# A change to a kernel

A Trainium2 kernel in raw Bass. Each change is traced through the code before it is run; then its result is given, and at the end why.

## The inputs

From the reference program:

~~~python
D_MODEL = 1024
BATCH = 1
SEQ = 256
DEPTH = 4
CHUNK = 64
N_MIXERS = 3
EPS = 1e-6
DSA_HEADS = 16
DSA_HEAD_DIM = D_MODEL // DSA_HEADS
IDX_HEADS = 8
IDX_DIM = 64
TOPK_MAX = 256
Q_BLOCK = CHUNK
DSA_IN = 3 * D_MODEL + IDX_HEADS * IDX_DIM + IDX_DIM + IDX_HEADS
NEG_INF = -1e30
RWKV_HEAD = 64
RWKV_HEADS = D_MODEL // RWKV_HEAD
LORA_DECAY = 64
LORA_A = 64
LORA_GATE = 128
GN_EPS = 64e-5
S5_GROUP = 16
S5_GROUPS = D_MODEL // S5_GROUP
S5_STATE = 64
DT_MIN = 1e-3
DT_MAX = 1e-1
D_FF = 2816
CONV_W = 3
N_A = (DEPTH + 2) // 3
N_B = (DEPTH + 1) // 3
N_C = DEPTH // 3
kernel_name = 'hybrid_dsa_rwkv7_s5_convffn'
~~~

The reference program's inputs, by name, type and shape:

~~~text
x: float32 [1, 256, 1024]
norm_mix: float32 [4, 1024]
norm_ffn: float32 [4, 1024]
dsa_w_in: float32 [2, 1024, 3656]
dsa_q_norm: float32 [2, 64]
dsa_k_norm: float32 [2, 64]
dsa_kidx_norm: float32 [2, 64]
dsa_w_out: float32 [2, 1024, 1024]
rwkv_mu: float32 [1, 6, 1024]
rwkv_w_rkv: float32 [1, 3, 1024, 1024]
rwkv_w0: float32 [1, 1024]
rwkv_w1: float32 [1, 1024, 64]
rwkv_w2: float32 [1, 64, 1024]
rwkv_a0: float32 [1, 1024]
rwkv_a1: float32 [1, 1024, 64]
rwkv_a2: float32 [1, 64, 1024]
rwkv_g1: float32 [1, 1024, 128]
rwkv_g2: float32 [1, 128, 1024]
rwkv_k_k: float32 [1, 1024]
rwkv_k_a: float32 [1, 1024]
rwkv_r_k: float32 [1, 16, 64]
rwkv_ln_g: float32 [1, 1024]
rwkv_ln_b: float32 [1, 1024]
rwkv_w_out: float32 [1, 1024, 1024]
s5_a_re: float32 [1, 64, 64]
s5_a_im: float32 [1, 64, 64]
s5_log_step: float32 [1, 64]
s5_b_re: float32 [1, 64, 64, 16]
s5_b_im: float32 [1, 64, 64, 16]
s5_c_re: float32 [1, 64, 16, 64]
s5_c_im: float32 [1, 64, 16, 64]
s5_d: float32 [1, 1024]
s5_w_glu: float32 [1, 1024, 2048]
s5_b_glu: float32 [1, 2048]
ffn_w_up: float32 [4, 1024, 5632]
ffn_conv_w: float32 [4, 3, 5632]
ffn_conv_b: float32 [4, 5632]
ffn_w_down: float32 [4, 2816, 1024]
~~~

## The kernel

This version passes the check below. Parts that the changes do not touch are left out, as marked.

~~~python
from contextlib import ExitStack
import numpy as np
import concourse.bass as bass
from concourse import mybir
ALU = mybir.AluOpType
# ... lines 6 to 11 stand in the diff
DEPTH = 4
DC = D // P
TT = T // P
HALF = 64
# ... lines 16 to 18 left out
IDX_HEADS = 8
TOPK = T // 4
Q_BLOCK = 64
F = 2816
FC = F // P
MASKED = -1e30
# ... lines 25 to 31 stand in the diff
UNITS = 4
S5_L = 8
# ... lines 34 to 37 left out
PAR = {}
# ... lines 39 to 44 left out
    PAR[_name] = (_n, _rows)
    _n += _rows
PAR_ROWS = _n
PAR_BLOCKS = -(-PAR_ROWS // P)
class Marks:
    def __init__(self, sem):
        self.sem, self.n = sem, 0
# ... lines 52 to 54 left out
        return self.n
class Plan:
# ... lines 57 to 67 stand in the diff
        self.tiles.append(key)
        self.tile[key] = (n, slot, self.slot_dmas[slot])
    def fill(self, key, bank):
        self.fills[bank] += 1
# ... lines 72 to 83 stand in the diff
        plan.next = 0
        if kind == 0:
            simple([(L, s, i) for s in "qkv" for i in range(4)])
# ... lines 87 to 89 left out
        elif kind == 1:
            simple([(L, s, i) for s in "rkv" for i in range(4)])
            simple([(L, "lora1", 0)], 3)
            plan.weights((L, "lora2", 0), 3)
            for s in "wag":
# ... lines 95 to 113 stand in the diff
    plan = make_plan(layers)
    ctx = ExitStack()
    with ctx:
        sems = {}
        def sem(*name):
            if name not in sems:
                sems[name] = ctx.enter_context(nc.semaphore("_".join(str(x) for x in name)))
            return sems[name]
# ... lines 122 to 128 stand in the diff
        mean_all = sb("mean_all", P)
        mean_head = sb("mean_head", P)
        sum_head = sb("sum_head", P)
        rstd = sb("rstd", T)
# ... lines 133 to 138 left out
        causal = sb("causal", P)
        swap = sb("swap", P)
        sign = sb("sign", 1)
# ... lines 142 to 166 stand in the diff
            earlier = [x for x in layers if x < L and (name in mlp_names or x % 3 == 0)]
# ... lines 168 to 174 stand in the diff
        for L in layers:
            if L % 3 == 0:
# ... lines 177 to 198 left out
            for j in range(FC // 2):
                freed[(L, "up", 2 * j)] = (("taps_done", L), 4 * j + 2)
                freed[(L, "up", 2 * j + 1)] = (("taps_done", L), 4 * j + 4)
# ... lines 202 to 217 stand in the diff
                act.activation(sq[:, 2 * m:2 * m + 2, :], xT[:, 2 * m:2 * m + 2, :],
                               ACT.Square).then_inc(sem("squares"), 1)
# ... lines 220 to 225 left out
        def norm_root(act, n):
            act.wait_ge(sem("mean_square"), n + 1)
            act.activation(rstd[:, :], banks[7][:, 0:T], ACT.Sqrt, bias=eps[:, 0:1]).then_inc(sem("root"), 1)
        def norm_scale(dve, n, gain, L):
# ... lines 230 to 238 stand in the diff
            eng.wait_ge(sem("h_ready"), DC * n + c + 1)
        def project(pe, key, rhs, ready=None):
            w = landed(pe, key)
# ... lines 242 to 248 left out
            mm.then_inc(sem("bank_full", plan.bank[key][0]), 1)
        def project_tokens(pe, key, lhs):
            w = landed(pe, key)
            wait_free(pe, key)
            for b in range(TT):
                for k in range(DC):
# ... lines 255 to 275 stand in the diff
        def rows(w, c0, k0=0, kn=DC, cn=TILE):
            v = w.rearrange("(k p) n -> p k n", p=P)
            cols = slice(c0, c0 + cn) if isinstance(c0, int) else bass.ds(c0, cn)
            return v[:, k0:k0 + kn, cols]
        def send_plain(sp, key, w, c0):
            send(sp, key, lambda dst: [(dst, rows(w, c0))])
        def send_dsa(sp, L):
# ... lines 283 to 289 left out
            send(sp, (L, "s", 0), lambda dst: [(dst[:, :, 0:HALF], rows(w, c, cn=HALF)),
                                               (dst[:, :, HALF:P], rows(w, c, cn=HALF)),
# ... lines 292 to 420 stand in the diff
        kiT = work[:, 3, 1024:1280]
        ki_sq = work[:, 3, 1280:1536]
# ... lines 423 to 427 left out
        bias = [work[:, 6, 512:640], work[:, 6, 768:1024]]
# ... lines 429 to 451 left out
        def dsa_pe(pe, L):
# ... lines 453 to 472 left out
            bank = bank_of(key)
# ... lines 474 to 479 left out
            mm.then_inc(sem("bank_full", plan.bank[key][0]), 1)
            pe.wait_ge(sem("ki_raw"), 2 + since("ki_raw", L))
            pe.matmul(banks[6][:, 0:T], mean_head[:, :], ki_sq, start=True, stop=True).then_inc(sem("ki_mean"), 1)
            def scores(u):
# ... lines 484 to 486 left out
                for i in range(HG):
                    bank = banks[2 * (u % 2) + i // 2]
# ... lines 489 to 515 left out
                    pe.wait_ge(sem("o_scaled"), u - 1 + since("o_scaled", L))
# ... lines 517 to 522 left out
                mm.then_inc(sem("o_full"), 1)
# ... lines 524 to 530 left out
            pe.wait_ge(sem("o_scaled"), NU + since("o_scaled", L))
# ... lines 532 to 535 left out
                mm.then_inc(sem("ot_full"), 1)
            pe.wait_ge(sem("ot_copied"), 4 + since("ot_copied", L))
            for m in range(4):
                project(pe, (L, "o", m), oT)
        def dsa_act(act, L):
# ... lines 541 to 562 left out
                               ACT.Copy).then_inc(sem("v_ready"), 1)
# ... lines 564 to 586 left out
                    act.wait_ge(sem("o_full"), u - 1 + since("o_full", L))
# ... lines 588 to 590 left out
            for u in range(NU):
# ... lines 592 to 595 left out
                for i in range(HG):
                    r = slice(i * nk * P, (i + 1) * nk * P)
                    n, m = u * HG + i, u * HG + order(0, i)
                    act.activation(prob[:, u % 2, r], att[:, u % 2, r], ACT.Exp, bias=neg_max[:, n:n + 1],
                                   scale=HALF ** -0.5, accum_out=row_sum[:, m:m + 1]).then_inc(sem("exp_done"), 1)
# ... lines 601 to 604 left out
                act.wait_ge(sem("ot_full"), qt + 1 + since("ot_full", L))
# ... lines 606 to 608 left out
                                   ACT.Copy).then_inc(sem("ot_copied"), 1)
        dsa_step = Marks(sem("dsa_step"))
        def dsa_dve(dve, L):
            j = L // 3
            step = dsa_step
            def then(ins):
                dve.wait_ge(step.sem, step.mark(ins))
            for i in range(8):
# ... lines 617 to 620 left out
                pair = x[:, 2 * m:2 * m + 2, :].rearrange("p a b -> p (a b)")
# ... lines 622 to 640 left out
            def scale_values(u):
                qt, h0, _ = unit(u)
                dve.wait_ge(sem("o_full"), u + 1 + since("o_full", L))
# ... lines 644 to 646 left out
                dve.tensor_tensor(o, banks[6 + u % 2][:, 0:HG * HALF].rearrange("p (h d) -> p h d", h=HG),
                                  recip[:, r].unsqueeze(2).to_broadcast([P, HG, HALF]),
                                  ALU.mult).then_inc(sem("o_scaled"), 1)
            for u in range(NU):
                qt, h0, nk = unit(u)
                dve.wait_ge(sem("att_full"), u + 1 + since("att_full", L))
                if u >= 2:
                    dve.wait_ge(sem("exp_done"), HG * (u - 1) + since("exp_done", L))
# ... lines 655 to 661 left out
                dve.wait_ge(sem("att_masked"), 2 * (u + 1) + since("att_masked", L))
# ... lines 663 to 665 left out
                dve.tensor_scalar(neg_max[:, r], row_max[:, r], -HALF ** -0.5, None,
                                  ALU.mult).then_inc(sem("neg_max"), 1)
# ... lines 668 to 674 stand in the diff
        rT, bonus, gT, y0T = (slot_view(i, DC, T) for i in (4, 5, 6, 7))
        dh = slot_view(8, DC, T)
        mixed = [slot_view(i, DC, T) for i in (9, 10, 11)]
# ... lines 678 to 682 left out
        GROUP = 5888
        SHARED = 8 * 2048 + 2 * GROUP
        def group(par_, first, n):
            base = 8 * 2048 + par_ * GROUP + first
# ... lines 687 to 719 left out
        def rwkv_pe(pe, L):
# ... lines 721 to 727 left out
            bank = bank_of(key)
# ... lines 729 to 733 left out
            mm.then_inc(sem("bank_full", plan.bank[key][0]), 1)
# ... lines 735 to 744 left out
                    mm.then_inc(sem("bank_full", plan.bank[key][0]), 1)
# ... lines 746 to 760 left out
            def natural(hp):
                X, Y, _ = bank3(hp)
# ... lines 763 to 770 left out
            def products(hp, h):
                X, Y, Z = bank3(hp)
# ... lines 773 to 796 left out
                def step(hp):
                    p = hp % 2
                    pe.wait_ge(*((sem("base_done"), hp + 1) if l == 0 else (sem("tt_done"), level(l - 1, hp))))
                    for u in range(UNITS):
                        mm = pe.matmul(bank3(hp)[0][:, unit_cols(u)], MM[p][:, 1, u, :], Tm[p][:, unit_cols(u)],
                                       start=True, stop=True)
                    mm.then_inc(sem("z_full"), 1)
                return step
            def t_product(l):
                def step(hp):
                    p = hp % 2
                    _, Y, Z = bank3(hp)
                    pe.wait_ge(sem("z_done"), level(l, hp))
                    for u in range(UNITS):
                        c = unit_cols(u)
                        mm = pe.matmul(Y[:, c], Zm[p][:, c], TmT[p][:, c], start=True, stop=True)
                    if l < NLEV - 1:
                        for u in range(UNITS):
                            c = unit_cols(u)
                            mm = pe.matmul(Z[:, c], TmT[p][:, c], Zm[p][:, c], start=True, stop=True)
                    mm.then_inc(sem("t_full"), 1)
# ... lines 818 to 828 left out
            def outputs(hp):
                p = hp % 2
                X, Y, _ = bank3(hp)
# ... lines 832 to 839 left out
            def transitions(hp):
                p = hp % 2
                Z, Q = bank3(hp)[2], banks[6 + p]
# ... lines 843 to 968 left out
        def rwkv_dve(dve, L):
            step = Marks(sem("rwkv_step"))
            n = norm_index(L, 0)
            def then(ins):
                dve.wait_ge(step.sem, step.mark(ins))
# ... lines 974 to 997 left out
            dve.wait_ge(sem("bank_full", plan.bank[(L, "lora1", 0)][0]), plan.bank[(L, "lora1", 0)][1])
# ... lines 999 to 1109 left out
            for q in range(4):
                pair = slice(2 * q, 2 * q + 2)
                dve.wait_ge(sem("y_mean"), q + 1)
                dve.tensor_tensor(yc[:, pair, :], y0T[:, pair, :], banks[6][:, :].rearrange("p (a b) -> p a b", a=2),
                                  ALU.subtract).then_inc(sem("centred"), 1)
# ... lines 1115 to 1117 left out
                for c in (2 * q, 2 * q + 1):
                    dve.tensor_scalar(yc[:, c, :], yc[:, c, :], col("rwkv_ln_g", c), col("rwkv_ln_b", c), ALU.mult,
                                      ALU.add).then_inc(step.sem, 1)
                    step.n += 1
# ... lines 1122 to 1128 stand in the diff
        tok = flat[0:S5_N, 16384:24576]
        h_tok = tok.rearrange("p (g s c) -> p g s c", g=S5_G, s=S5_L)
# ... lines 1131 to 1152 left out
        TURNS, ANGLE, CO_ARG, DEN, B_RE, B_IM, TMP = 4, 5, 6, 7, 8, 9, 10
        U_RE, U_IM, GROW = 12, 20, 28
# ... lines 1155 to 1161 stand in the diff
                for half, part in enumerate((re, im)):
                    r = half_rows(half)
                    pool.dma_start(b_raw[r, v], A[f"s5_b_{part}"][0].rearrange("g p c -> p g c")).then_inc(sem("s5_in"), 16)
                    pool.dma_start(c_rows[:, v, :, half * HALF:(half + 1) * HALF],
                                   A[f"s5_c_{part}"][0].rearrange("(b g) c p -> (g c) b p", g=DC)).then_inc(sem("s5_in"), 16)
            for v, part in enumerate(("re", "im")):
# ... lines 1168 to 1173 stand in the diff
            fill_factors(pool, L, GC, c_raw, 2, work[:, 9, :], "gc")
        def fill_factors(eng, L, dst, raw, v, tmp, name):
# ... lines 1176 to 1181 left out
            for q in range(4):
                g = slice(q * G4, (q + 1) * G4)
                out_ = dst[:, q * 2048:(q + 1) * 2048].rearrange("p (g k c) -> p g k c", g=G4, k=S5_L)
                t = tmp.rearrange("p (g k c) -> p g k c", g=G4, k=S5_L)
                chain.mark(eng.tensor_tensor(out_, spread(raw[:, 0, g]), along(coef[:, v, :, g]), ALU.mult))
                if q:
                    eng.wait_ge(sem(name + "_done"), q)
                chain.mark(eng.tensor_tensor(t, spread(raw[:, 1, g]), along(coef[:, v + 1, :, g]), ALU.mult))
                eng.wait_ge(chain.sem, chain.n)
                eng.tensor_tensor(out_, out_, t, ALU.subtract).then_inc(sem(name + "_done"), 1)
        def s5_act(act, L):
            act.wait_ge(sem("s5_in"), 16 * 13)
            act.activation(step_col, step_col, ACT.Exp).then_inc(sem("step_exp"), 1)
            for i in range(4):
                act.wait_ge(sem("c_full"), i + 1)
                v, b = divmod(i, 2)
                dst = c_raw[:, v, b * 32:(b + 1) * 32, :].rearrange("p g c -> p (g c)")
                act.activation(dst, banks[i][:, :], ACT.Copy,
                               scale=sign[:, 0:1] if v == 0 else 1.0).then_inc(sem("c_ready"), 1)
            for i in range(16):
                act.wait_ge(sem("h_full"), i + 1)
                act.activation(h_tok[:, 32 * (i % 2):32 * (i % 2) + 32, i // 2, :],
                               banks[i % 4][0:S5_N, :].rearrange("p (g c) -> p g c", c=S5_C), ACT.Copy).then_inc(sem("htok_done"), 1)
            for i in range(4):
                act.wait_ge(sem("u_full"), i + 1)
                act.activation(u_all[:, i * 512:(i + 1) * 512], banks[i][:, :], ACT.Copy).then_inc(sem("u_done"), 1)
            act.wait_ge(sem("as_ready"), 1)
            for k in range(S5_L):
                for v, s in ((0, -1.0), (1, 1.0)):
                    act.activation(coef[:, 2 * v, k, :], small(AS_RE), ACT.Exp,
                                   scale=s * (k + 1)).then_inc(sem("mag_done"), 1)
# ... lines 1213 to 1216 left out
            act.activation(small(U_RE), small(CO_ARG), ACT.Sin, bias=half_pi[:, 0:1],
                           scale=-1.0).then_inc(sem("sin_done"), 1)
# ... lines 1219 to 1226 left out
            for m in range(4):
                act.wait_ge(sem("ys5_done"), 2 * m + 2)
                pair = y_s5[:, 2 * m:2 * m + 2, :]
                act.activation(pair, pair, ACT.Gelu_apprx_tanh).then_inc(sem("gelu_done"), 1)
            for m in range(4):
                wait_full(act, (L, "glu", 2 * m + 1))
                for b in range(2):
                    c = 2 * m + b
                    act.activation(glu_gate[:, c, :], bank_of((L, "glu", 2 * m + 1))[:, b * T:(b + 1) * T], ACT.Sigmoid,
                                   bias=col("s5_b_glu", DC + c)).then_inc(sem("glu_gate"), 1)
# ... lines 1237 to 1325 left out
        def s5_dve(dve, L):
            step = Marks(sem("s5_step"))
            def then(ins):
                dve.wait_ge(step.sem, step.mark(ins))
# ... lines 1330 to 1462 left out
            for m in range(4):
# ... lines 1464 to 1475 left out
                pair = xT[:, 2 * m:2 * m + 2, :]
                dve.tensor_tensor(pair, pair, glu_out[:, 2 * (m % 2):2 * (m % 2) + 2, :],
                                  ALU.add).then_inc(sem("x_ready"), 1)
                dve.wait_ge(sem("x_ready"), updates(L) + m + 1)
        x_tok = slot_view(0, TT, D)
        par_rows = slot_view(1, PAR_BLOCKS, P)
        def load_sp(sp):
            for b in range(TT):
                sp.dma_start(x_tok[:, b, :], A["x"][0, b * P:(b + 1) * P, :]).then_inc(sem("x_in"), 16)
        def load_params(q):
            count = 0
            for name, (first, n) in PAR.items():
                a = A[name]
                if name.startswith("dsa"):
                    for r in range(n):
                        row = first + r
                        for half in range(2):
                            q.dma_start(par_rows[row % P:row % P + 1, row // P, half * HALF:(half + 1) * HALF],
                                        a[r:r + 1, :]).then_inc(sem("par_in"), 16)
                            count += 1
                    continue
                letters = "abcd"[:len(a.shape)]
                flat = a.rearrange(f"{' '.join(letters)} -> ({' '.join(letters)})").rearrange("(r c) -> r c", c=P)
                r = 0
                while r < n:
                    row = first + r
                    m = min(n - r, P - row % P)
                    q.dma_start(par_rows[row % P:row % P + m, row // P, :], flat[r:r + m, :]).then_inc(sem("par_in"), 16)
                    count += 1
                    r += m
            return count
        par_dmas = sum(2 * n if name.startswith("dsa") else (first + n - 1) // P - first // P + 1
                       for name, (first, n) in PAR.items())
        def constants(pool):
# ... lines 1510 to 1515 stand in the diff
            step.n += 1
            pool.memset(eps[:, 0:1], EPS).then_inc(step.sem, 1)
# ... lines 1518 to 1524 stand in the diff
                then(pool.memset(x[HALF:P, HALF:P], value))
            pool.affine_select(out=ident[:, :], in_=ident[:, :], compare_op=ALU.not_equal, fill=1.0, base=0,
                               pattern=[[-1, P]], channel_multiplier=1).then_inc(sem("constants"), 1)
        def chunk_constants(pool):
            step = Marks(sem("chunk_constant_step"))
            def then(ins):
                pool.wait_ge(step.sem, step.mark(ins))
# ... lines 1532 to 1565 left out
            pool.tensor_copy(head_eye[HALF:P, :], ident[HALF:P, HALF:P]).then_inc(sem("chunk_constants"), 1)
        def load_pe(pe):
            pe.wait_ge(sem("constants"), 1)
# ... lines 1569 to 1581 left out
        def load_dve(dve):
# ... lines 1583 to 1586 left out
            for i in range(2):
                dve.wait_ge(sem("par_full"), i + 1)
                dve.tensor_copy(par[:, i * 512:(i + 1) * 512], banks[4 + i][:, :]).then_inc(sem("par_ready"), 1)
# ... lines 1590 to 1599 left out
        def store_act(act):
            for m in range(4):
                act.wait_ge(sem("out_full"), m + 1)
                act.activation(out_tok[:, :, 2 * m * P:(2 * m + 2) * P],
                               banks[m][:, :].rearrange("p (b n) -> p b n", b=TT), ACT.Copy).then_inc(sem("out_ready"), 1)
        def store_sp(sp):
            for m in range(4):
                sp.wait_ge(sem("out_ready"), m + 1)
                c = slice(2 * m * P, (2 * m + 2) * P)
                sp.dma_start(out[0].rearrange("(b p) d -> p b d", p=P)[:, :, c], out_tok[:, :, c]).then_inc(sem("stored"), 16)
            sp.wait_ge(sem("stored"), 64)
        block = ctx.enter_context(nc.Block())
        @block.sync
        def _(sp):
            load_sp(sp)
            for L in layers:
                [send_dsa, send_rwkv, send_s5][L % 3](sp, L)
                send_mlp(sp, L)
            store_sp(sp)
# ... lines 1619 to 1638 stand in the diff
        def _(pe):
            load_pe(pe)
# ... lines 1641 to 1644 left out
                mlp_pe(pe, L)
            store_pe(pe)
# ... lines 1647 to 1656 stand in the diff
    import numpy as _np
    import concourse.bacc as _bacc
# ... lines 1659 to 1670 left out
~~~

## The check

Each version is built for the chip and then run in the instruction-level simulator with its race detector on. The run must end, and the outputs must be finite and agree with the reference within bounds. A version can fail by a data race, a semaphore race, a deadlock, NaN or inf, wrong values, a read of memory that it has not written, or a refusal by the build. The simulator fills memory that was never written with NaN and refuses most reads of bytes that still belong to an earlier tile.

## Change 1, to the kernel above

~~~diff
--- before.py
+++ after.py
@@ -6,6 +6,7 @@
 ACT = mybir.ActivationFunctionType
 AX_X = mybir.AxisListType.X
 F32 = mybir.dt.float32
+F32R = mybir.dt.float32r
 P = 128
 D = 1024
 T = 256
@@ -25,7 +26,9 @@
 TAKEN = -3e38
 TILE = 256
 SLOT = DC * TILE
-NSLOT = 6
+NSLOT = 3
+NSPLIT = 2
+ROUND = 6
 NBANK = 6
 CH = 32
 NCH = T // CH
@@ -57,11 +60,16 @@
     def __init__(self):
         self.tiles = []
         self.tile = {}
-        self.release = {}
+        self.used = {}
+        self.split = {}
+        self.split_tiles = []
         self.slot_dmas = [0] * NSLOT
         self.fills = [0] * NBANK
         self.bank = {}
-    def weights(self, key, dmas=1):
+    def weights(self, key, dmas=1, split=False):
+        if split:
+            self.split[key] = len(self.split_tiles)
+            self.split_tiles.append(key)
         n = len(self.tiles)
         slot = n % NSLOT
         self.slot_dmas[slot] += 16 * dmas
@@ -72,12 +80,12 @@
         self.bank[key] = (bank, self.fills[bank])
 def make_plan(layers):
     plan = Plan()
-    def simple(keys, dmas=1):
+    def simple(keys, dmas=1, split=False):
         for i, key in enumerate(keys):
-            plan.weights(key, dmas)
+            plan.weights(key, dmas, split)
             plan.fill(key, plan.next % NBANK)
             plan.next += 1
-            plan.release[plan.tile[key][0]] = ("bank_full", plan.bank[key])
+            plan.used[key] = ("bank_full", plan.bank[key])
     plan.next = 0
     for L in layers:
         kind = L % 3
@@ -95,19 +103,18 @@
                 for i in range(4):
                     plan.fill((L, s, i), plan.next % NBANK)
                     plan.next += 1
-            plan.release[plan.tile[(L, "lora2", 0)][0]] = ("bank_full", plan.bank[(L, "g", 3)])
+            plan.used[(L, "lora2", 0)] = ("bank_full", plan.bank[(L, "g", 3)])
             simple([(L, "o", i) for i in range(4)])
         else:
             simple([(L, "glu", i) for i in range(8)])
         plan.next = 0
-        simple([(L, "up", i) for i in range(2 * FC // 2)])
+        simple([(L, "up", i) for i in range(2 * FC // 2)], split=True)
         for m in range(4):
             for g in range(3):
-                plan.weights((L, "down", m, g))
+                plan.weights((L, "down", m, g), split=True)
             plan.fill((L, "down", m), 4 + m % 2)
             for g in range(3):
-                n = plan.tile[(L, "down", m, g)][0]
-                plan.release[n] = (("down_part", L), 2 * m + g + 1) if g < 2 else \
+                plan.used[(L, "down", m, g)] = (("down_part", L), 2 * m + g + 1) if g < 2 else \
                     ("bank_full", plan.bank[(L, "down", m)])
     return plan
 def trunk(nc, A, out, layers=(0, 1, 2, 3)):
@@ -122,7 +129,6 @@
         def sb(name, *shape):
             return ctx.enter_context(nc.sbuf_tensor(name, [P, *shape], F32))
         xT = sb("xT", DC, T)
-        hT = sb("hT", DC, T)
         ring = sb("ring", NSLOT, SLOT)
         par = sb("par", PAR_BLOCKS * P)
         ident = sb("ident", P)
@@ -142,25 +148,35 @@
         half_pi = sb("half_pi", 1)
         lam8 = sb("lam8", 3, S5_G)
         eps = sb("eps", 2)
-        work = sb("work", 16, 2048)
+        area_at = -(-nc.sbuf_base // 64) * 64
+        def placed(name, slot, shape, dtype=F32R):
+            return nc.alloc_sbuf_tensor_at(name, [P, *shape], dtype, offset=area_at + int(slot * 2048) * 4)
+        work = placed("work", 0, [20, 2048], F32)
+        w_high = [placed(f"w_high{i}", s, [2, DC, P]) for i, s in enumerate((17, 18))]
+        w_low = [placed(f"w_low{i}", s, [2, DC, P]) for i, s in enumerate((19, 15))]
+        inner_high = placed("inner_high", 0, [FC, T])
+        inner_low = placed("inner_low", FC * T / 2048, [FC, T])
+        x_high = placed("x_high", 7, [DC, T])
+        x_low = placed("x_low", 8, [DC, T])
         banks = [ctx.enter_context(nc.psum_tensor(f"bank{i}", [P, 512], F32)) for i in range(8)]
         def slot_view(s, a, b):
             return work[:, s, 0:a * b].rearrange("p (a b) -> p a b", a=a)
-        def col(name, i=0):
-            base = PAR[name][0]
-            return par[:, base + i:base + i + 1] if isinstance(i, int) else par[:, bass.ds(i + base, 1)]
+        def col(name, i=0, r=0):
+            i += PAR[name][0]
+            return par[:, i:i + 1] if isinstance(r, int) else par[:, bass.ds(r * ROUND + i, 1)]
         def bank_of(key):
             return banks[plan.bank[key][0]]
         def wait_full(eng, key, more=0):
             b, n = plan.bank[key]
-            eng.wait_ge(sem("bank_full", b), n + more)
+            eng.wait_ge(sem("bank_full", b), more + n)
         per_layer = dict(tap2_done=2 * FC, tap1_done=2 * FC, taps_done=2 * FC, silu_done=FC // 2,
-                         inner_ready=FC // 2, down_part=8,
+                         inner_ready=FC // 2, inner_rounded=FC // 2, gated_done=FC // 2, down_part=8,
                          qk_raw=8, qk_squares=8, qk_mean=8, qk_root=8, qk_normed=8, v_ready=4, qi_ready=2,
                          ki_raw=2, ki_squares=1, ki_mean=1, ki_root=1, ki_ready=1, logits=2, relu_done=6,
                          att_full=8, att_masked=16, neg_max=8, exp_done=32, pt_full=8, pt_copied=12,
-                         o_full=8, o_scaled=8, ot_full=2, ot_copied=4)
-        mlp_names = ("tap2_done", "tap1_done", "taps_done", "silu_done", "inner_ready", "down_part")
+                         o_full=8, o_scaled=8, ot_full=2, ot_rounded=4, ot_ready=4)
+        mlp_names = ("tap2_done", "tap1_done", "taps_done", "silu_done", "inner_ready", "inner_rounded", "gated_done",
+                     "down_part")
         def since(name, L):
             if name not in per_layer:
                 return 0
@@ -168,7 +184,8 @@
             return per_layer[name] * len(earlier)
         def signal(name):
             return sem(name[0]), since(*name) if len(name) > 1 else 0
-        sq = slot_view(15, DC, T)
+        hT = slot_view(16, DC, T)
+        sq = slot_view(13, DC, T)
         def updates(L, ffn=0):
             return 4 * (1 + 2 * layers.index(L) + ffn)
         freed = {}
@@ -202,16 +219,56 @@
             for m in range(4):
                 freed[(L, "down", m)] = (("x_ready",), updates(L, 1) + m + 1)
         by_fill = {v: k for k, v in plan.bank.items()}
-        def wait_free(pe, key, more=0):
+        def wait_free(pe, key):
             b, n = plan.bank[key]
             if n > 1:
                 name, value = freed[by_fill[(b, n - 1)]]
                 done, offset = signal(name)
-                pe.wait_ge(done, value + offset + more)
-        def landed(pe, key, rounds=0):
+                pe.wait_ge(done, value + offset)
+        PER_ROUND = ROUND // NSLOT * 16
+        def landed(eng, key, r=0):
             _, slot, count = plan.tile[key]
-            pe.wait_ge(sem("weights_in", slot), count + rounds)
+            eng.wait_ge(sem("weights_in", slot), r * PER_ROUND + count)
             return ring[:, slot, :].rearrange("p (k n) -> p k n", n=TILE)
+        def wait_used(eng, key, r=0):
+            name, at = plan.used[key]
+            if name == "bank_full":
+                eng.wait_ge(sem("bank_full", at[0]), r + at[1])
+            else:
+                done, offset = signal(name)
+                eng.wait_ge(done, at + offset)
+        def rows_of(key):
+            return min(DC, FC - key[3] * DC) if key[1] == "down" else DC
+        def split_part(key, b, w):
+            n = plan.split[key] % NSPLIT
+            k = rows_of(key)
+            return w[:, 0:k, b * P:(b + 1) * P], w_high[n][:, b, 0:k, :], w_low[n][:, b, 0:k, :]
+        def round_weights(act, key, r=0):
+            n = plan.split[key]
+            w = landed(act, key, r)
+            if n >= NSPLIT:
+                wait_used(act, plan.split_tiles[n - NSPLIT], r)
+            for b in range(2):
+                raw, high, _ = split_part(key, b, w)
+                act.activation(high, raw, ACT.Copy).then_inc(sem("w_rounded", b), 1)
+        def rest_of_weights(eng, key, b, r=0):
+            n = plan.split[key]
+            w = ring[:, plan.tile[key][1], :].rearrange("p (k n) -> p k n", n=TILE)
+            raw, high, low = split_part(key, b, w)
+            eng.wait_ge(sem("w_rounded", b), r * ROUND + n + 1)
+            eng.tensor_tensor(low, raw, high.bitcast(F32), ALU.subtract).then_inc(sem("w_split", b), 1)
+        def ahead(split, eng, key, *block, r=0):
+            n = plan.split[key] + NSPLIT
+            if n < len(plan.split_tiles) and plan.split_tiles[n][0] == key[0]:
+                split(eng, plan.split_tiles[n], *block, r=r)
+        def split_weights(pe, key, b, r=0):
+            n = plan.split[key]
+            pe.wait_ge(sem("w_split", b), r * ROUND + n + 1)
+            return w_high[n % NSPLIT][:, b], w_low[n % NSPLIT][:, b]
+        def product(pe, out_, lhs, rhs, start, stop):
+            pe.matmul(out_, lhs[0], rhs[0], start=start, stop=False, skip_group_check=True)
+            pe.matmul(out_, lhs[0], rhs[1], start=False, stop=False, skip_group_check=True)
+            return pe.matmul(out_, lhs[1], rhs[0], start=False, stop=stop, skip_group_check=True)
         def norm_squares(act, n):
             for m in range(4):
                 act.wait_ge(sem("x_ready"), 4 * n + m + 1)
@@ -230,9 +287,18 @@
             dve.wait_ge(sem("root"), n + 1)
             dve.reciprocal(rstd[:, :], rstd[:, :]).then_inc(sem("rstd"), 1)
             dve.wait_ge(sem("rstd"), n + 1)
+            for c in range(DC + 1):
+                if c < DC:
+                    dve.scalar_tensor_tensor(out=hT[:, c, :], in0=xT[:, c, :], scalar=col(gain, L * DC + c),
+                                             in1=rstd[:, :], op0=ALU.mult, op1=ALU.mult).then_inc(sem("h_ready"), 1)
+                if c and gain == "norm_ffn":
+                    dve.wait_ge(sem("h_rounded"), DC * (n // 2) + c)
+                    dve.tensor_tensor(x_low[:, c - 1, :], hT[:, c - 1, :], x_high[:, c - 1, :].bitcast(F32),
+                                      ALU.subtract).then_inc(sem("h_split"), 1)
+        def norm_round(act, n):
             for c in range(DC):
-                dve.scalar_tensor_tensor(out=hT[:, c, :], in0=xT[:, c, :], scalar=col(gain, L * DC + c),
-                                         in1=rstd[:, :], op0=ALU.mult, op1=ALU.mult).then_inc(sem("h_ready"), 1)
+                wait_h(act, n, c)
+                act.activation(x_high[:, c, :], hT[:, c, :], ACT.Copy).then_inc(sem("h_rounded"), 1)
         def norm_index(L, ffn):
             return 2 * layers.index(L) + ffn
         def wait_h(eng, n, c=DC - 1):
@@ -255,21 +321,30 @@
                     mm = pe.matmul(bank_of(key)[:, b * TILE:(b + 1) * TILE], lhs[:, k, b * P:(b + 1) * P], w[:, k, :],
                                    start=k == 0, stop=k == DC - 1)
             mm.then_inc(sem("bank_full", plan.bank[key][0]), 1)
-        def add_residual(dve, L, s, start):
-            for m in range(4):
+        def add_residual(dve, L, s):
+            for m in range(4):
+                if s == "down":
+                    for g in range(3):
+                        ahead(rest_of_weights, dve, (L, s, m, g), 0)
                 wait_full(dve, (L, s, m))
                 pair = xT[:, 2 * m:2 * m + 2, :]
                 dve.tensor_tensor(pair, pair, bank_of((L, s, m))[:, :].rearrange("p (a b) -> p a b", a=2),
                                   ALU.add).then_inc(sem("x_ready"), 1)
-        def send(sp, key, pieces):
-            n, slot, _ = plan.tile[key]
-            if n >= NSLOT:
-                (name, at) = plan.release[n - NSLOT]
-                if name == "bank_full":
-                    sp.wait_ge(sem("bank_full", at[0]), at[1])
+        def first_splits(split, eng, L, *block):
+            for k in range(NSPLIT):
+                split(eng, (L, "up", k), *block)
+        def wait_slot(sp, key, r=0):
+            n = plan.tile[key][0] - NSLOT
+            if n >= 0:
+                old = plan.tiles[n]
+                if old in plan.split:
+                    for b in range(2):
+                        sp.wait_ge(sem("w_split", b), r * ROUND + plan.split[old] + 1)
                 else:
-                    done, offset = signal(name)
-                    sp.wait_ge(done, at + offset)
+                    wait_used(sp, old)
+        def send(sp, key, pieces, r=0):
+            slot = plan.tile[key][1]
+            wait_slot(sp, key, r)
             dst = ring[:, slot, :].rearrange("p (k n) -> p k n", n=TILE)
             for place, src in pieces(dst):
                 sp.dma_start(place, src).then_inc(sem("weights_in", slot), 16)
@@ -292,129 +367,144 @@
                                                (dst[:, :, P:P + IDX_HEADS], rows(w, c + HALF, cn=IDX_HEADS))])
             for i in range(4):
                 send_plain(sp, (L, "o", i), A["dsa_w_out"][L // 3], i * TILE)
+        UP_TILES = FC
+        LOOPED = UP_TILES // ROUND - 1
+        REST = ROUND * (LOOPED + 1)
         def send_mlp(sp, L):
             up, down = A["ffn_w_up"][L], A["ffn_w_down"][L]
-            def up_round(i, tiles):
-                for k in range(tiles):
-                    c0 = (k % 2) * F + (k // 2) * TILE + i * (3 * TILE)
-                    key = (L, "up", k) if not isinstance(i, int) else (L, "up", k + 6 * i)
-                    if isinstance(i, int):
-                        send_plain(sp, key, up, c0)
-                        continue
-                    n, slot, _ = plan.tile[key]
-                    b, full = plan.bank[key]
-                    sp.wait_ge(sem("bank_full", b), full + i)
-                    dst = ring[:, slot, :].rearrange("p (k n) -> p k n", n=TILE)
-                    sp.dma_start(dst, rows(up, c0 + 3 * TILE)).then_inc(sem("weights_in", slot), 16)
-            up_round(0, 6)
-            with sp.Fori(0, 2) as i:
-                up_round(i, 6)
-            up_round(3, 4)
+            def up_tile(k, r=0):
+                c0 = k % 2 * F + k // 2 * TILE
+                send(sp, (L, "up", k), lambda dst: [(dst, rows(up, c0 + r * (ROUND // 2 * TILE)))], r)
+            for k in range(ROUND):
+                up_tile(k)
+            with sp.Fori(0, LOOPED) as r:
+                for k in range(ROUND, 2 * ROUND):
+                    up_tile(k, r)
+            for k in range(REST, UP_TILES):
+                up_tile(k)
             for m in range(4):
                 for g in range(3):
-                    kn = min(DC, FC - g * DC)
+                    kn = rows_of((L, "down", m, g))
                     send(sp, (L, "down", m, g),
                          lambda dst: [(dst[:, 0:kn, :], rows(down, m * TILE, g * DC, kn))])
-        inner = work[:, 0:3, :].rearrange("p a b -> p (a b)")[:, 0:FC * T].rearrange("p (c t) -> p c t", t=T)
-        conv = work[:, 3:5, :].rearrange("p a b -> p (a b)")[:, 0:3 * 1024].rearrange(
+        conv = work[:, 9:11, :].rearrange("p a b -> p (a b)")[:, 0:3 * 1024].rearrange(
             "p (j h c t) -> p j h c t", j=3, h=2, c=2)
-        UP_ROUNDS, UP_REST = divmod(FC // 2, 3)
+        gated = work[:, 10:12, :].rearrange("p a b -> p (a b)")[:, 1024:2560].rearrange(
+            "p (j c t) -> p j c t", j=3, c=2)
+        def over_up_tiles(eng, pair):
+            for j in range(ROUND // 2):
+                pair(j, 0)
+            with eng.Fori(0, LOOPED) as r:
+                for j in range(ROUND // 2, ROUND):
+                    pair(j, r)
+            for j in range(REST // 2, UP_TILES // 2):
+                pair(j, 0)
+        PJ = ROUND // 2
         def mlp_pe(pe, L):
             n = norm_index(L, 1)
-            def up_tile(k, i, first):
-                key = (L, "up", k)
-                w = landed(pe, key, 16 * i)
-                if isinstance(i, int):
-                    wait_free(pe, key)
-                else:
-                    name, value = freed[key]
-                    done, offset = signal(name)
-                    pe.wait_ge(done, (i - 1) * 12 + (value + offset))
-                bank = plan.bank[key][0]
-                for b in range(2):
-                    for c in range(DC):
-                        if first and b == 0:
-                            wait_h(pe, n, c)
-                        mm = pe.matmul(banks[bank][:, b * T:(b + 1) * T], w[:, c, b * P:(b + 1) * P], hT[:, c, :],
-                                       start=c == 0, stop=c == DC - 1)
-                mm.then_inc(sem("bank_full", bank), 1)
-            for k in range(6):
-                up_tile(k, 0, k == 0)
-            with pe.Fori(1, UP_ROUNDS) as i:
-                for k in range(6):
-                    up_tile(k, i, False)
-            for k in range(6 * UP_ROUNDS, 6 * UP_ROUNDS + 2 * UP_REST):
-                up_tile(k, 0, False)
+            def pair(j, r):
+                for h in range(2):
+                    key = (L, "up", 2 * j + h)
+                    if j >= PJ:
+                        name, value = freed[(L, "up", 2 * j + h - ROUND)]
+                        done, offset = signal(name)
+                        pe.wait_ge(done, r * (4 * PJ) + (value + offset))
+                    else:
+                        wait_free(pe, key)
+                    bank = plan.bank[key][0]
+                    for b in range(2):
+                        high, low = split_weights(pe, key, b, r)
+                        for c in range(DC):
+                            if j == 0 and h == 0 and b == 0:
+                                pe.wait_ge(sem("h_split"), DC * (n // 2) + c + 1)
+                            mm = product(pe, banks[bank][:, b * T:(b + 1) * T], (high[:, c, :], low[:, c, :]),
+                                         (x_high[:, c, :], x_low[:, c, :]), c == 0, c == DC - 1)
+                    mm.then_inc(sem("bank_full", bank), 1)
+            over_up_tiles(pe, pair)
             for m in range(4):
                 key = (L, "down", m)
                 bank = plan.bank[key][0]
                 wait_free(pe, key)
                 for g in range(3):
-                    w = landed(pe, (L, "down", m, g))
                     if m == 0:
                         pe.wait_ge(sem("inner_ready"), min(4 * (g + 1), FC // 2) + since("inner_ready", L))
-                    kn = min(DC, FC - g * DC)
+                    kn = rows_of((L, "down", m, g))
                     for b in range(2):
+                        high, low = split_weights(pe, (L, "down", m, g), b)
                         for k in range(kn):
-                            mm = pe.matmul(banks[bank][:, b * T:(b + 1) * T], w[:, k, b * P:(b + 1) * P],
-                                           inner[:, g * DC + k, :], start=g == 0 and k == 0 and b == 0,
-                                           stop=g == 2 and k == kn - 1, skip_group_check=True)
+                            c = g * DC + k
+                            mm = product(pe, banks[bank][:, b * T:(b + 1) * T], (high[:, k, :], low[:, k, :]),
+                                         (inner_high[:, c, :], inner_low[:, c, :]),
+                                         g == 0 and k == 0 and b == 0, g == 2 and k == kn - 1)
                     mm.then_inc(sem("down_part") if g < 2 else sem("bank_full", bank), 1)
         def mlp_act(act, L):
-            def step(j, i, jj):
+            def round_inner(j, r):
+                act.wait_ge(sem("gated_done"), r * PJ + (j + 1 + since("gated_done", L)))
+                act.activation(inner_high[:, at(2 * j, r), :], gated[:, j % 3], ACT.Copy).then_inc(sem("inner_rounded"), 1)
+            def pair(j, r):
                 for h in range(2):
-                    key = (L, "up", 2 * (j if isinstance(i, int) else jj) + h)
-                    wait_full(act, key, 0 if isinstance(i, int) else i)
-                    if not isinstance(i, int) or j >= 3:
-                        act.wait_ge(sem("inner_ready"), j - 2 + since("inner_ready", L))
-                    bank = bank_of(key)
+                    key = (L, "up", 2 * j + h)
+                    wait_full(act, key, r)
                     for b in range(2):
                         c = h * FC + 2 * j + b
-                        act.activation(conv[:, jj, h, b, :], bank[:, b * T:(b + 1) * T], ACT.Identity,
-                                       bias=col("ffn_conv_b", c + L * 2 * FC),
-                                       scale=col("ffn_conv_w", c + (L * 3 + 2) * 2 * FC)).then_inc(sem("tap2_done"), 1)
-                act.wait_ge(sem("taps_done"), 4 * j + 2 + since("taps_done", L))
-                act.activation(conv[:, jj, 0], conv[:, jj, 0], ACT.Silu).then_inc(sem("silu_done"), 1)
-            for jj in range(3):
-                step(jj, 0, jj)
-            with act.Fori(1, UP_ROUNDS) as i:
-                for jj in range(3):
-                    step(i * 3 + jj, i, jj)
-            for j in range(3 * UP_ROUNDS, FC // 2):
-                step(j, 0, j % 3)
+                        act.activation(conv[:, j % 3, h, b, :], bank_of(key)[:, b * T:(b + 1) * T], ACT.Identity,
+                                       bias=col("ffn_conv_b", c + L * 2 * FC, r),
+                                       scale=col("ffn_conv_w", c + (L * 3 + 2) * 2 * FC, r)).then_inc(sem("tap2_done"), 1)
+                    ahead(round_weights, act, key, r=r)
+                act.wait_ge(sem("taps_done"), r * (4 * PJ) + (4 * j + 2 + since("taps_done", L)))
+                act.activation(conv[:, j % 3, 0], conv[:, j % 3, 0], ACT.Silu).then_inc(sem("silu_done"), 1)
+                if j:
+                    round_inner(j - 1, r)
+            over_up_tiles(act, pair)
+            round_inner(UP_TILES // 2 - 1, 0)
+            for m in range(4):
+                for g in range(3):
+                    ahead(round_weights, act, (L, "down", m, g))
+        def at(c, r, n=2):
+            return slice(c, c + n) if isinstance(r, int) else bass.ds(r * ROUND + c, n)
+        def mlp_pool(pool, L):
+            def rest_of_inner(j, r):
+                pool.wait_ge(sem("inner_rounded"), r * PJ + (j + 1 + since("inner_rounded", L)))
+                pool.tensor_tensor(inner_low[:, at(2 * j, r), :], gated[:, j % 3],
+                                   inner_high[:, at(2 * j, r), :].bitcast(F32), ALU.subtract).then_inc(sem("inner_ready"), 1)
+            def pair(j, r):
+                for h in range(2):
+                    ahead(rest_of_weights, pool, (L, "up", 2 * j + h), 1, r=r)
+                if j:
+                    rest_of_inner(j - 1, r)
+            over_up_tiles(pool, pair)
+            rest_of_inner(UP_TILES // 2 - 1, 0)
+            for m in range(4):
+                for g in range(3):
+                    ahead(rest_of_weights, pool, (L, "down", m, g), 1)
         def mlp_dve(dve, L):
-            def step(j, i, jj):
+            def pair(j, r):
                 for h in range(2):
-                    key = (L, "up", 2 * (j if isinstance(i, int) else jj) + h)
-                    bank = bank_of(key)
+                    bank = bank_of((L, "up", 2 * j + h))
                     for tap in (1, 0):
                         for b in range(2):
                             c = h * FC + 2 * j + b
                             lag = 2 - tap
                             if tap == 1:
-                                dve.wait_ge(sem("tap2_done"), 4 * j + 2 * h + 2 + since("tap2_done", L))
+                                dve.wait_ge(sem("tap2_done"), r * (4 * PJ) + (4 * j + 2 * h + 2 + since("tap2_done", L)))
                                 done = sem("tap1_done")
                             else:
-                                dve.wait_ge(sem("tap1_done"), 4 * j + 2 * h + b + 1 + since("tap1_done", L))
+                                dve.wait_ge(sem("tap1_done"), r * (4 * PJ) + (4 * j + 2 * h + b + 1 + since("tap1_done", L)))
                                 done = sem("taps_done")
-                            row = conv[:, jj, h, b, lag:T]
+                            row = conv[:, j % 3, h, b, lag:T]
                             dve.scalar_tensor_tensor(
                                 out=row, in0=bank[:, b * T:(b + 1) * T - lag],
-                                scalar=col("ffn_conv_w", c + (L * 3 + tap) * 2 * FC),
+                                scalar=col("ffn_conv_w", c + (L * 3 + tap) * 2 * FC, r),
                                 in1=row, op0=ALU.mult, op1=ALU.add).then_inc(done, 1)
-                dve.wait_ge(sem("silu_done"), j + 1 + since("silu_done", L))
-                dve.wait_ge(sem("taps_done"), 4 * j + 4 + since("taps_done", L))
-                pair = slice(2 * j, 2 * j + 2) if isinstance(i, int) else bass.ds(j * 2, 2)
-                dve.tensor_tensor(inner[:, pair, :], conv[:, jj, 0], conv[:, jj, 1],
-                                  ALU.mult).then_inc(sem("inner_ready"), 1)
-            for jj in range(3):
-                step(jj, 0, jj)
-            with dve.Fori(1, UP_ROUNDS) as i:
-                for jj in range(3):
-                    step(i * 3 + jj, i, jj)
-            for j in range(3 * UP_ROUNDS, FC // 2):
-                step(j, 0, j % 3)
-            add_residual(dve, L, "down", updates(L, 1))
+                    ahead(rest_of_weights, dve, (L, "up", 2 * j + h), 0, r=r)
+                dve.wait_ge(sem("silu_done"), r * PJ + (j + 1 + since("silu_done", L)))
+                dve.wait_ge(sem("taps_done"), r * (4 * PJ) + (4 * j + 4 + since("taps_done", L)))
+                if j >= 3:
+                    dve.wait_ge(sem("inner_ready"), r * PJ + (j - 2 + since("inner_ready", L)))
+                dve.tensor_tensor(gated[:, j % 3], conv[:, j % 3, 0], conv[:, j % 3, 1],
+                                  ALU.mult).then_inc(sem("gated_done"), 1)
+            over_up_tiles(dve, pair)
+            add_residual(dve, L, "down")
         qT, kT = slot_view(0, DC, T), slot_view(1, DC, T)
         v_tok = slot_view(2, TT, D)
         qiT = work[:, 3, 0:1024].rearrange("p (c t) -> p c t", t=T)
@@ -668,7 +758,7 @@
                 if u:
                     scale_values(u - 1)
             scale_values(NU - 1)
-            add_residual(dve, L, "o", updates(L))
+            add_residual(dve, L, "o")
         flat = work[:, :, :].rearrange("p a b -> p (a b)")
         big = flat[:, 0:4 * 2048].rearrange("p (h s t) -> p h s t", h=DC, s=4)
         PT_all = flat[:, 0:4 * 2048].rearrange("p (h s c j) -> p h s c j", h=DC, s=2, j=HALF)
@@ -1122,7 +1212,7 @@
                 dve.wait_ge(step.sem, step.n)
                 then(dve.tensor_tensor(yc[:, pair, :], yc[:, pair, :], bonus[:, pair, :], ALU.add))
                 dve.tensor_tensor(y0T[:, pair, :], yc[:, pair, :], gT[:, pair, :], ALU.mult).then_inc(sem("gated"), 1)
-            add_residual(dve, L, "o", updates(L))
+            add_residual(dve, L, "o")
         NCOL = S5_G * S5_N
         GW = S5_L * S5_C
         FB, GC = flat[:, 0:8192], flat[:, 8192:16384]
@@ -1155,7 +1245,7 @@
         def send_s5(sp, L):
             for i in range(8):
                 send_plain(sp, (L, "glu", i), A["s5_w_glu"][0], (i % 2) * D + (i // 2) * TILE)
-        def s5_pool(pool, L):
+        def s5_load(pool, L):
             if layers.index(L):
                 pool.wait_ge(sem("x_ready"), updates(L) - 4)
             for v, (re, im) in enumerate((("re", "im"), ("im", "re"))):
@@ -1168,6 +1258,7 @@
                 for half in range(2):
                     pool.dma_start(a_rows[:, v, half * HALF:(half + 1) * HALF], A[f"s5_a_{part}"][0]).then_inc(sem("s5_in"), 16)
             pool.dma_start(step_col, A["s5_log_step"].rearrange("a g -> g a")).then_inc(sem("s5_in"), 16)
+        def s5_pool(pool, L):
             pool.wait_ge(sem("coef_done"), 2)
             pool.wait_ge(sem("c_ready"), 4)
             pool.wait_ge(sem("u_done"), 4)
@@ -1510,6 +1601,7 @@
             step = Marks(sem("constant_step"))
             def then(ins):
                 pool.wait_ge(step.sem, step.mark(ins))
+            pool.memset(par_rows[:, PAR_BLOCKS - 1, :], 0.0).then_inc(sem("par_cleared"), 1)
             pool.memset(ident[:, :], 0.0).then_inc(step.sem, 1)
             step.n += 1
             pool.memset(mean_all[:, :], 1.0 / D).then_inc(step.sem, 1)
@@ -1518,7 +1610,6 @@
             step.n += 1
             pool.memset(eps[:, 1:2], GN_EPS).then_inc(step.sem, 1)
             step.n += 1
-            then(pool.memset(par_rows[:, PAR_BLOCKS - 1, :], 0.0))
             for x, value in ((mean_head, 1.0 / HALF), (sum_head, 1.0)):
                 then(pool.memset(x[:, :], 0.0))
                 then(pool.memset(x[0:HALF, 0:HALF], value))
@@ -1619,20 +1710,29 @@
         @block.gpsimd
         def _(pool):
             constants(pool)
-            pool.wait_ge(sem("constants"), 1)
-            load_params(pool)
             chunk_constants(pool)
-            for L in layers:
+            pool.wait_ge(sem("chunk_constants"), 1)
+            for i, L in enumerate(layers):
+                if i == 0 and L % 3 == 2:
+                    s5_load(pool, L)
                 if L % 3:
                     [None, rwkv_pool, s5_pool][L % 3](pool, L)
+                if i + 1 < len(layers) and layers[i + 1] % 3 == 2:
+                    s5_load(pool, layers[i + 1])
+                first_splits(rest_of_weights, pool, L, 1)
+                mlp_pool(pool, L)
         @block.scalar
         def _(act):
+            act.wait_ge(sem("par_cleared"), 1)
+            load_params(act)
             for L in layers:
                 norm_squares(act, norm_index(L, 0))
                 norm_root(act, norm_index(L, 0))
                 [dsa_act, rwkv_act, s5_act][L % 3](act, L)
+                first_splits(round_weights, act, L)
                 norm_squares(act, norm_index(L, 1))
                 norm_root(act, norm_index(L, 1))
+                norm_round(act, norm_index(L, 1))
                 mlp_act(act, L)
             store_act(act)
         @block.tensor
@@ -1647,10 +1747,12 @@
         @block.vector
         def _(dve):
             load_dve(dve)
-            dve.wait_ge(sem("chunk_constants"), 1)
             for L in layers:
                 norm_scale(dve, norm_index(L, 0), "norm_mix", L)
+                if L % 3:
+                    dve.wait_ge(sem("chunk_constants"), 1)
                 [dsa_dve, rwkv_dve, s5_dve][L % 3](dve, L)
+                first_splits(rest_of_weights, dve, L, 0)
                 norm_scale(dve, norm_index(L, 1), "norm_ffn", L)
                 mlp_dve(dve, L)
 def kernel(**inputs):
~~~

### Trace

1. Hunks in order.
- F32R is added. NSLOT goes from 6 to 3, with NSPLIT=2 and ROUND=6.
- Plan: `release` becomes `used`, and `split` numbering is added for up and down tiles.
- hT leaves its own buffer for work slot 16. sq moves from slot 15 to 13. work grows from 16 to 20 slots at a fixed address, with w_high, w_low, inner_high, inner_low, x_high and x_low placed over it.
- `col` takes a round r.
- `per_layer` gains inner_rounded, gated_done, ot_rounded and ot_ready, and loses ot_copied.
- Helpers for slots, splits and products arrive, with semaphores w_rounded and w_split. norm_scale and norm_round add h_rounded and h_split.
- MLP code for SP, PE, ACT, Pool and DVE is rewritten, for all of these but SP around `over_up_tiles`. conv moves to slots 9 to 10.5, gated to 10.5 to 11.25.
- s5_load is separated from s5_pool. The par memset gets par_cleared, and parameter DMAs move to ACT.
- Engine bodies call first_splits, mlp_pool and norm_round. The DVE chunk_constants wait moves.

2. Space. A slot is 2048*4 = 8192 B. work adds 4 slots (32768 B), ring gives back 3 (24576 B), and hT gives back 8*256*4 = 8192 B. The net is zero apart from at most 63 B of alignment.

3. Do the overlays collide in the MLP? inner_high is 22*256 = 5632 words, slots 0 to 2.75, and inner_low runs to 5.5. x_high is 7, x_low 8, conv 9 to 10.5, gated 10.5 to 11.25, sq 13, w_low[1] 15, hT 16, w_high 17 and 18, w_low[0] 19. These are disjoint. The S5 input places (b_raw, c_rows) are in lines left out, so their relation to slots 7 to 13 stays open.

4. Up loop. UP_TILES=22, so LOOPED = 22//6-1 = 2 and REST=18. Tiles 0..5 are peeled, r=0 gives 6..11, r=1 gives 12..17, and 18..21 follow. `landed` adds r*PER_ROUND = r*32: six tiles over three slots put two DMAs of 16 on each slot per round, so tile 12 is count(6)+32. Correct. Split parity is n%2 and the slot is n%3, both with period dividing 6, so static views hold in the loop.

5. Ring reuse. Loading up tile 6 waits for w_split of tile 3 at split+1 on both b. At r=1 it adds 6, which is tile 9. Both DVE (b=0) and Pool (b=1) must have read the raw tile, and each waits for ACT's rounding. Thus ACT has read it too. For up tile 0 the old tile is (L,"o",1), not split, and `wait_used` waits for its bank_full.

6. Can the split chain lock? ACT rounds tile n after tile n-2 is used. Pair j on ACT waits for bank_full of tile 2j, which PE produces from splits made two tiles ahead. For tile 0, first_splits supplies tiles 0 and 1. DVE's first_splits comes before norm_scale, and ACT's before norm_squares. The down tiles continue the same chain: the last up pair feeds (down,0,0) and (down,0,1). At a layer's end `ahead` tests `[0] == key[0]`. No cycle appears.

7. gated reuse. DVE waits inner_ready >= j-2 before writing gated j%3, so Pool's read of pair j-3 is over, and Pool had waited for ACT's inner_rounded. conv j%3 is rewritten by ACT at pair j. ACT ran round_inner(j-2) during pair j-1, waiting gated_done j-1, which covers DVE's multiply on pair j-3. Closed.

8. Rounded operands. x_low is written by DVE after h_rounded 8*(n//2)+c. PE waits h_split at the first use of each c, and x_high precedes it through h_rounded. n for FFN is odd, so n//2 counts earlier FFN norms correctly.

9. Startup. The par_rows memset signals par_cleared, and ACT waits for it before the parameter DMAs. The non-DSA mixers keep their chunk_constants wait on DVE.

10. Does any code still need the removed `ot_copied` entry? `since` says `if name not in per_layer: return 0`. The DSA code is not in the diff around these lines: ACT still ends its copy with `ACT.Copy).then_inc(sem("ot_copied"), 1)`, and PE still has `pe.wait_ge(sem("ot_copied"), 4 + since("ot_copied", L))`. Nothing printed increments ot_rounded or ot_ready.

11. Numbers. layers = (0,1,2,3), and DSA runs for L=0 and L=3. Each DSA layer adds 4, as the old entry said. At L=0 the wait is 4+0, correct. At L=3 the old table gave `earlier`=[0], so 4+4 = 8. The new one gives 4+0 = 4, which layer 0 already reached. PE passes at once.

12. Does something else order PE behind the copies? Directly before, PE issues the transposes with `mm.then_inc(sem("ot_full"), 1)`. ACT starts copying out of PSUM only after `act.wait_ge(sem("ot_full"), qt + 1 + since(...))`. PE then enters `project(pe, (L, "o", m), oT)`, called without `ready`. `landed` concerns the weight DMA only, and weights may be prefetched during attention. `wait_free` concerns an earlier fill of the bank; the DSA `freed` entries are left out. An entry naming ot_copied would itself have lost its offset. The printed wait was the one carrying this edge, so ACT's writes of oT and PE's reads stand unordered in layer 3. The engines run independently and meet only through semaphores.

13. What the reads would hit: those bytes of work were written in earlier layers, so stale finite data is likelier than NaN. A race detector sees the missing edge before an output comparison.

14. Weighing. The lost offset at L=3 is certain from printed lines. Build legality of the F32R operands and the hidden S5 overlay are only possible risks. No deadlock was found. The forecast is a data race on oT between ACT's copies and PE's output projection in layer 3.

Verdict before the run: it fails with a data race (chance of passing: 4 in 100).

### Result

The version failed with a data race.

~~~text
RaceCondition: Single-core race (core 0)
WRITE(work_49) without proper synchronization with prior op READ(work_49) which is PE instruction #7791, but this WRITE is only synchronized with PE instructions through #7782.
Prior Instruction I-11844 :  PE Matmult wait:S[v_ready]>=6 out=[dt.float32@bank3_set:[[512, 128], [1, 256]]] in=[dt.float32@work_49_set+22528:[[40960, 128], [1, 256]], dt.float32@ring_set:[[6144, 128], [1, 128]]] start_tensor_calc=True stop_tensor_calc=False tile_size=(128, 128) tile_position=(0, 0) 
Current Instruction I-3461 : ACT Activation wait:S[ot_full]>=3 out=[dt.float32@work_49_set+22528:[[40960, 128], [256, 4], [1, 128]]] in=[dt.float32@bank0_set:[[512, 128], [1, 512]], 0, 1, 0] func=ActivationFunctionType.Copy  update:S[ot_copied]++1
  F
~~~

## Trying a fix

Steps 10 to 12 found this fault. The ACT write waits for `ot_full` 3, so it is layer 3's first oT copy and updates `ot_copied`; the PE read is likely the first output projection. Restoring `ot_copied=4` gives both printed users their layer offset; nothing printed uses `ot_rounded` or `ot_ready`.

~~~diff
--- before.py
+++ after.py
@@ -175,5 +175,5 @@
                          ki_raw=2, ki_squares=1, ki_mean=1, ki_root=1, ki_ready=1, logits=2, relu_done=6,
                          att_full=8, att_masked=16, neg_max=8, exp_done=32, pt_full=8, pt_copied=12,
-                         o_full=8, o_scaled=8, ot_full=2, ot_rounded=4, ot_ready=4)
+                         o_full=8, o_scaled=8, ot_full=2, ot_copied=4)
         mlp_names = ("tap2_done", "tap1_done", "taps_done", "silu_done", "inner_ready", "inner_rounded", "gated_done",
                      "down_part")
~~~

At layer 3 `since("ot_copied", L)` becomes 4, so PE waits for 8, which needs all four of that layer's copies. Layer 0 still waits for 4. The copies wait only for `ot_full`, issued earlier by PE, so no cycle arises and no space changes. The run had already reached layer 3 attention, past the S5 overlay. What remains is the rest of layer 3's attention with its output projection, layer 3's MLP, the store and the output comparison, where a hidden fault could still show. Chance of passing: 90 in 100.

The patched version passed the check.

The pass confirms that layer 3's PE wait of 8 clears the race and that nothing else fails the check; the patched version was not run on a chip. The patch cures the fault and gives up only two entries that no printed line reads. The cause's "gives both printed users their layer offset" is false: only PE's wait calls `since`, and ACT's increment takes no offset. The try's "The copies wait only for `ot_full`" rests partly on left-out lines around those copies; the message shows that wait for the first copy, and the pass shows that the patched version does not deadlock in the simulator.

## Why change 1 failed

The deciding rule is the code's own cumulative semaphore counts: a wait in a later layer orders anything there only if its threshold includes the earlier layers' increments. Before the change, the `ot_copied=4` entry in `per_layer` supplied that offset and protected the projection.

A chip would be harmed too: the Trainium skill's architecture overview says that engines run in parallel and synchronize only through semaphores, so PE can read `oT` before it is copied. Which values result was not run.

The trace in hindsight. The forecast was right, by the right cause. Steps 10 to 12 decided it.

Step 5 is false for layer 2: "For up tile 0 the old tile is (L,"o",1)". There the tile three back is `(2, "glu", 5)`, also unsplit.

Step 12 left the bank-free wait open, since the DSA `freed` entries are left out. The message shows a wait on `v_ready`, which gives no edge to the copies. Step 13's stale-data remark was a guess. The patched version's pass settles for the simulator the doubts about F32R legality and the S5 overlay.

To carry over. When a change renames or drops an entry in a table of per-layer semaphore counts, check every remaining increment and wait under the old name, and compute the threshold for the second layer that uses it, especially where a missing name silently yields offset 0.
